# A change to a kernel

A Trainium2 kernel in raw Bass. Each change is traced through the code before it is run; then its result is given, and at the end why.

## The inputs

From the reference program:

~~~python
D_MODEL = 1024
BATCH = 1
SEQ = 256
DEPTH = 2
N_A_LAYERS = DEPTH // 2
N_B_LAYERS = DEPTH - N_A_LAYERS
N_DENSE = (DEPTH + 1) // 2
N_MOE = DEPTH // 2
HEAD_DIM = 64
N_HEADS = D_MODEL // HEAD_DIM
LORA_DECAY = 64
LORA_ICLR = 64
LORA_VRES = 32
LORA_GATE = 160
GN_EPS = 64e-5
LN_EPS = 1e-5
MOBA_BLOCK = 256
MOBA_TOPK = 3
QUERY_CHUNK = 64
D_FF = 2816
N_EXPERTS = 8
TOP_K_EXPERTS = 2
D_FF_EXPERT = 3584
DEEPNORM_ALPHA = (2.0 * DEPTH) ** 0.25
DEEPNORM_BETA = (8.0 * DEPTH) ** -0.25
GRID_W = 64
CTX_LEN = 256
EPS = 1e-6
NEG_INF = -1e30
NA_HEADS = 8
NA_HEAD_DIM = 64
NA_WIN_ROWS = 8
NA_WIN_COLS = 16
NA_WIDTH = NA_HEADS * NA_HEAD_DIM
ML_HEADS = 4
ML_HEAD_DIM = 128
ML_WIDTH = ML_HEADS * ML_HEAD_DIM
ML_CHUNK = 128
ML_CONV = 3
ML_GATES = 4 * ML_HEADS
EVEN_IN = 3 * NA_WIDTH + 4 * ML_WIDTH + ML_GATES
EVEN_OUT = NA_WIDTH + ML_WIDTH
MLA_HEADS = 16
MLA_NOPE = 64
MLA_ROPE = 32
MLA_V = 64
MLA_QK_DIM = MLA_NOPE + MLA_ROPE
MLA_Q_RANK = 256
MLA_KV_RANK = 128
def setup_inputs(seed=0):
    out = dict(first_inputs(seed))
    for name, value in second_inputs(seed + 1).items():
        if name != "x":
            out[name + "_2"] = value
    return out
def setup_inputs(seed=0):
    import zlib
    import numpy as np
    out = dict(_drawn_inputs(seed))
    spreads = {}
    factors = {'rwkv_decay_w1': 8.0,
     'rwkv_decay_w2': 8.0,
     'rwkv_iclr_a0': 5.005,
     'rwkv_iclr_a1': 4.636,
     'rwkv_iclr_a2': 4.84,
     'rwkv_k_k': 4.723,
     'rwkv_k_a': 4.995,
     'rwkv_gn_g': 4.918,
     'rwkv_gn_b': 8.0,
     'ffn_conv_b_2': 4.297,
     'ev_conv_b_2': 8.0,
     'ev_rpb_2': 8.0,
     'od_q_norm_g_2': 8.0,
     'od_kv_norm_g_2': 3.126}
    for name, (base, spread) in spreads.items():
        noise = np.random.default_rng([zlib.crc32(name.encode()), seed]).standard_normal(out[name].shape)
        drawn = base * np.exp(spread * noise) if base else spread * noise
        out[name] = jnp.asarray(drawn.astype(out[name].dtype))
    for name, factor in factors.items():
        out[name] = (out[name] * factor).astype(out[name].dtype)
    return out
~~~

## The kernel

This version passes the check below. Parts that the changes do not touch are left out, as marked.

~~~python
import math
from contextlib import ExitStack
import concourse.bass as bass
from concourse import mybir
F32 = mybir.dt.float32
U32 = mybir.dt.uint32
F32R = mybir.dt.float32r
ALU = mybir.AluOpType
ACT = mybir.ActivationFunctionType
AX = mybir.AxisListType.X
P = 128
D = 1024
KT = D // P
T = 256
TT = T // P
CH = 2048
# ... lines 17 to 24 left out
        self.h, self.n, self.base = handle, 0, 0
    def up(self, by=1):
        self.n += by
        return self.h, by
    def at(self, k):
        return self.h, self.base + k
    def now(self):
        return self.h, self.n
class Kern:
    def __init__(self, nc, ctx, ins, out):
        self.nc, self.ctx, self.i, self.out = nc, ctx, ins, out
# ... lines 36 to 38 left out
        self.landed = [sem(f"weights_landed{s}") for s in range(R)]
# ... lines 40 to 42 left out
        self.load = Sig(sem("small_loads"))
# ... lines 44 to 48 left out
        self.front = {n: Sig(sem(f"front_{n}")) for n in (
            "x_loaded", "low_loaded", "low2_loaded", "mix_loaded", "masks_loaded", "later_loaded", "low", "squashed",
            "mixed", "wide", "wide_read", "gate", "gate_read", "small", "kmod_made", "k_read", "summed", "floored",
            "rooted", "summed_g", "grown", "r_read", "bonus_in", "bonus_out", "x_read", "v_read")}
        self.wkv = {n: Sig(sem(f"wkv_{n}")) for n in (
            "w_made", "w_kept", "d_made", "d_kept", "side_made", "side_kept", "eyes", "zeros", "norm_ask",
            "norm_root", "norm_loaded")}
# ... lines 56 to 60 left out
        self.gating = {n: Sig(sem(f"gating_{n}")) for n in (
            "gated", "asked", "given", "summed", "u_made", "u_turned", "peaked", "peaks_back", "args_made", "tapped",
            "active", "rows_kept")}
        self.scan = {n: Sig(sem(f"scan_{n}")) for n in (
            "spread", "broad", "weights", "scored", "keyed", "added", "grown", "weighted", "summed", "scaled", "mixed",
            "read", "turned", "norm_ask", "norm_root", "normed", "flipped", "placed", "gain_in")}
        self.ps = [ctx.enter_context(nc.psum_tensor(f"bank{b}", [P, 512], F32)) for b in range(8)]
        self.plan, self.taken, self.issued, self.later = [], 0, 0, []
        self.ident = sb("ident", [P, P])
        self.ones = sb("ones", [P, P])
        self.junk = sb("junk", [P, 1])
        self.wide = sb("condition_wide", [P, KT, 32])
        self.nphase, self.uniq = 0, 0
    def sig(self, n):
        out = self.free_sigs[:n]
        for s in out:
            s.base = s.n
        return out
    def begin(self):
        self.nphase += 1
        for s in (self.used, self.dve, self.act, self.pool, self.load):
            s.base = s.n
        self.used.base = self.taken
        return self.nc.Block(f"phase{self.nphase}", no_gpsimd_drain=True)
# ... lines 85 to 89 left out
    def stream(self, sp):
        for dst, src in self.later:
            load(self, sp, dst, src)
        self.later = []
        while self.issued < min(self.taken + R, len(self.plan)):
            n = self.issued
            if n >= R:
                sp.wait_ge(self.used.h, n - R + 1)
            sp.dma_start(self.ring[:, n % R, :], self.plan[n]).then_inc(self.landed[n % R], 16)
            self.issued += 1
    def v(self, eng, ins, sig=None):
        s = sig or self.dve
        ins.then_inc(*s.up())
        eng.wait_ge(*s.now())
    def a(self, eng, ins, sig=None):
        s = sig or self.act
        ins.then_inc(*s.up())
        eng.wait_ge(*s.now())
    def g(self, eng, ins, sig=None):
# ... lines 109 to 111 left out
def scratch(K, st, *shapes):
    K.uniq += 1
    return [st.enter_context(K.nc.sbuf_tensor(f"s{K.uniq}_{n}", list(s), F32)) for n, s in enumerate(shapes)]
def load(K, eng, dst, src):
    eng.dma_start(dst, src).then_inc(*K.load.up(16))
def bc(ap, shape):
    return ap.broadcast_to(list(shape))
# ... lines 119 to 122 left out
        def _(pool):
            K.g(pool, nc.gpsimd.memset(K.ident[:, :], 0.0))
            K.g(pool, nc.gpsimd.memset(K.ones[:, :], 1.0))
            K.g(pool, nc.gpsimd.memset(K.wide[:, :, :], 0.0))
            K.g(pool, nc.gpsimd.affine_select(out=K.ident[:, :], in_=K.ident[:, :], compare_op=ALU.not_equal,
                                              fill=1.0, base=0, pattern=[[-1, P]], channel_multiplier=1))
        @block.sync
        def _(sp):
            K.stream(sp)
def load_phase(K, pairs):
    with K.begin() as block:
        @block.scalar
        def _(act):
            for dst, src in pairs:
                load(K, act, dst, src)
            act.wait_ge(*K.load.now())
class Split:
    def __init__(self, K, st, chunks, depth, rows=None):
        self.K, self.first, self.rows = K, K.taken, rows
# ... lines 142 to 144 left out
        self.hi, self.lo = new("w_high", 2 * depth, CH // 2), new("w_low", 2 * depth, CH // 2)
# ... lines 146 to 148 left out
        self.half, self.high, self.low = K.free_sigs[11:14]
# ... lines 150 to 153 left out
    def at(self, c, i):
        return c % self.depth * 2 + i
    def act(self, act, done):
        K = self.K
# ... lines 158 to 171 left out
        K = self.K
# ... lines 173 to 184 left out
def linear_cols(K, jobs, zero=None):
    nc = K.nc
    evac, zeroed = K.sig(2)
# ... lines 188 to 207 left out
            def _(pool):
                K.g(pool, nc.gpsimd.memset(zero, 0.0), zeroed)
        @block.scalar
        def _(act):
            n = 0
            if zero is not None:
                act.wait_ge(*zeroed.at(1))
            for x, chunks, fn in jobs:
                tok = x.shape[2]
                nb = tok // 256
                for c in range(chunks):
                    act.wait_ge(*K.used.at(n + 1))
                    for h in range(2):
                        o = K.ps[n % 3 * 2 + (h if nb == 2 else 0)][:, (0 if nb == 2 else h * tok):][:, 0:tok]
                        last = fn(act, c, h, o)
                    K.a(act, last, evac)
                    n += 1
        @block.sync
        def _(sp):
            K.stream(sp)
def mm_rows(K, pe, x, kts, first=True, final=True, banks=(0, 1, 2, 3), tts=TT):
# ... lines 229 to 239 left out
def linear_rows(K, x, kts, evac, tts=TT, after=None, sqrts=None, root_bufs=(), depth=2, loads=(), tail=None):
# ... lines 241 to 268 left out
            def _(act):
                for dst, src in loads:
                    load(K, act, dst, src)
                if depth:
                    parts.act(act, chunks)
                if sqrts:
                    roots(K, act, *sqrts, root_bufs)
                if tail:
                    tail[1](act)
            @block.vector
            def _(dve):
                if depth:
                    parts.dve(dve, chunks)
                if loads:
                    dve.wait_ge(*K.load.now())
                dve.wait_ge(*K.used.at(chunks))
                if tail:
                    tail[2](dve)
                for tt in range(0 if tail else tts):
                    for h in range(2):
                        K.v(dve, evac(dve, tt, h, K.ps[tt * 2 + h][:, :]))
                if after:
                    after(dve)
            @block.sync
            def _(sp):
                K.stream(sp)
def to_cols(K, rows, cols, tiles, tts=TT, evac=None, width=P, zero=None):
    nc = K.nc
    done, read = K.sig(2)
    jobs = [(tt, j) for tt in range(tts) for j in range(tiles)]
    with K.begin() as block:
        @block.tensor
        def _(pe):
            for n, (tt, j) in enumerate(jobs):
                if n % 4 == 0 and n >= 32:
                    pe.wait_ge(*read.at(n // 4 - 7))
                last = nc.tensor.transpose(K.ps[n // 4 % 8][0:width, n % 4 * P:n % 4 * P + P],
                                           rows(tt, j), K.ident[:, :])
                if n % 4 == 3 or n == len(jobs) - 1:
                    last.then_inc(*done.up())
        @block.scalar
        def _(act):
            for n, (tt, j) in enumerate(jobs):
                if n % 4 == 0:
                    act.wait_ge(*done.at(n // 4 + 1))
                src = K.ps[n // 4 % 8][0:width, n % 4 * P:n % 4 * P + P]
                last = evac(j, tt, src) if evac else nc.scalar.activation(cols(j, tt), src, ACT.Copy)
                if n % 4 == 3 or n == len(jobs) - 1:
                    last.then_inc(*read.up())
            act.wait_ge(*read.now())
        if zero is not None:
            @block.gpsimd
            def _(pool):
                K.g(pool, nc.gpsimd.memset(zero, 0.0))
        @block.sync
        def _(sp):
            K.stream(sp)
def roots(K, act, ask, given, bufs):
    for n, buf in enumerate(bufs):
        act.wait_ge(*ask.at(n + 1))
        K.nc.scalar.activation(buf, buf, ACT.Sqrt).then_inc(*given.up())
def rsqrt(K, dve, ins, buf, sqrts):
    ask, given = sqrts
    K.v(dve, ins, ask)
    dve.wait_ge(*given.at(ask.n - ask.base))
    K.v(dve, K.nc.vector.reciprocal(buf, buf))
def layer_norm(K, dve, z, out, small, g, b, width, groups, eps, sqrts):
    nc = K.nc
    st, mv, rs = small
# ... lines 338 to 350 left out
def gated_hidden(K, st, x, hid, chunks, conv=None):
# ... lines 352 to 448 left out
        def _(sp):
            K.stream(sp)
def rwkv_front(K, units, cols, bones, hsel, bonus, dstate, edge, loads):
    nc, i = K.nc, K.i
    V, A = nc.vector, nc.scalar
    S = K.front
    unit = lambda n, pat="p (j t) -> p j t", **kw: units[:, n, :].rearrange(pat, **kw)
    w0, a0, k_k, k_a, r_k = (cols[:, n, :] for n in range(5))
    xx, vr, gr = unit(0, j=KT), unit(0, j=TT), unit(1, j=TT)
    rT, kT, aT, dec = (unit(n, j=KT) for n in (2, 3, 4, 5))
# ... lines 459 to 461 left out
    AR = units[:, 12:14, :].rearrange("p u (j c a t) -> p (u j) c a t", j=KT // 2, c=TT, a=2)
# ... lines 463 to 467 left out
    def up(ins, name):
        return ins.then_inc(S[name].h, 1)
    def at(name, n):
        return S[name].h, n
# ... lines 472 to 671 left out
            def _(sp):
                fetch(sp, "x_loaded", (xT[:, :, :], i["x_cols"]))
                fetch(sp, "low_loaded", (w1s[:, :, :], i["decay_w1"]), (a1s[:, :, :], i["iclr_a1"]),
                      (g1s[:, :, :], i["gate_g1"]))
                fetch(sp, "low2_loaded", (w2s[:, :], i["decay_w2"]), (a2s[:, :], i["iclr_a2"]),
                      (g2a[:, :], i["gate_g2"][0:P, :]), (g2b[:, :], i["gate_g2"][P:160, :]))
                K.stream(sp)
# ... lines 679 to 682 left out
        S = lambda *s: scratch(K, st, *s)
        units, = S([P, 14, CH])
        unit = lambda n, pat="p (j t) -> p j t", **kw: units[:, n, :].rearrange(pat, **kw)
        cols, = S([P, 5, KT])
# ... lines 687 to 701 left out
        project_residual_norm(K, st, yT, KT, xr, h1, 0, depth=1, loads=[(xr, i["x_rows"])])
def project_residual_norm(K, st, hT, kts, x, out, n, depth=2, loads=()):
# ... lines 704 to 711 left out
        for tt in range(TT):
            z = out[:, tt, :].unsqueeze(1)
            layer_norm(K, dve, z, z, (st_, mv, rs), g[:, :], b[:, :], D, 1, 1e-5, sqrts)
    linear_rows(K, hT, range(kts), evac, after=after, sqrts=sqrts, root_bufs=[rs[:, :]] * TT,
                depth=depth, loads=loads)
def wkv(K, AR, Bt, Kt, vr, G0, G1, G2, G3, Dm, DTs, Wm, tri, level, Brow, Krow, Sbd, dstate, bones, yr, gr, bonus, gg, gb, small):
    nc = K.nc
    V = nc.vector
    S = K.wkv
    XV, SV = AR[:, :, 0, 0, :], AR[:, :, 0, 1, :]
    G = (G0, G1, G2, G3)
    def up(ins, name):
        return ins.then_inc(S[name].h, 1)
# ... lines 725 to 895 left out
        def _(pool):
            for buf in (G2, G1, G3):
                up(nc.gpsimd.memset(buf[:, :, :], 0.0), "zeros")
            pool.wait_ge(S["zeros"].h, 3)
# ... lines 900 to 1032 left out
        def _(sp):
            K.stream(sp)
def attention(K, st, units, outs, room=None):
    nc = K.nc
    V = nc.vector
    N, NG = len(units), len(outs)
    width = lambda u: units[u][1].shape[1]
# ... lines 1040 to 1042 left out
    scored, ready, expd, turned, copied, applied, divided, flipped, landed = K.sig(9)
# ... lines 1044 to 1132 left out
        def _(sp):
            K.stream(sp)
# ... lines 1135 to 1141 left out
def causal_attention(K, h2, h3):
    i = K.i
    with ExitStack() as st:
        hT, kT, oT = scratch(K, st, *[[P, KT, T]] * 3)
        qT, = scratch(K, st, [P, 16, T])
        vr, mask = scratch(K, st, [P, TT, D], [P, P])
        K.uniq += 1
        one, low = (st.enter_context(K.nc.sbuf_tensor(f"s{K.uniq}_{n}", [P, P], F32R)) for n in ("one", "causal"))
# ... lines 1150 to 1159 left out
        units, outs = [], []
        for half in range(2):
# ... lines 1162 to 1188 left out
    V = nc.vector
# ... lines 1190 to 1192 left out
        rt, lg, cmp_, eq, rank, gates, e8, m8, nm, low = scratch(
            K, st, [P, KT, NE], [P, TT, NE], [P, TT, NE, NE], [P, TT, NE, NE], [P, TT, NE], [P, TT, NE],
            [P, TT, NE], [P, TT, NE], [P, TT], [P, NE, NE])
# ... lines 1196 to 1251 left out
            def _(act):
                K.a(act, nc.scalar.activation(K.wide[:, :, 0:2], cT[:, :, :], ACT.Silu))
                act.wait_ge(*req.at(1))
                K.a(act, nc.scalar.activation(e8[:, :, :], e8[:, :, :], ACT.Exp), got)
            @block.sync
            def _(sp):
                K.stream(sp)
# ... lines 1259 to 1262 left out
            def _(pe):
                n = pe.value_load(flag[0:1, 0:1], min_val=0, max_val=T)
                with pe.If(n > CAP):
                    dense[0](pe)
                with pe.Else():
                    routed[0](pe)
            @block.scalar
            def _(act):
                n = act.value_load(flag[0:1, 0:1], min_val=0, max_val=T)
                with act.If(n > CAP):
                    dense[1](act)
                with act.Else():
                    routed[1](act)
            @block.vector
            def _(dve):
                n = dve.value_load(flag[0:1, 0:1], min_val=0, max_val=T)
                with dve.If(n > CAP):
                    dense[2](dve)
                with dve.Else():
                    routed[2](dve)
# ... lines 1283 to 1302 left out
    V = nc.vector
    sg, hrow, hidT = scratch(K, st, [P, TT, 512], [P, TT, 512], [P, 4, T])
    gated, hready, added, tready, turned = K.dense_gated, K.dense_hid, K.dense_added, K.dense_flipped, K.dense_turned
# ... lines 1306 to 1379 left out
def routed_experts(K, h3, acc, gates, slot, iota, st):
    nc = K.nc
    V = nc.vector
# ... lines 1383 to 1389 left out
    S = K.routed
# ... lines 1391 to 1394 left out
    gate, up, flip = K.ps[0][0:CAP, :], K.ps[1][0:CAP, :], K.ps[4][:, 0:4 * CAP]
# ... lines 1396 to 1473 left out
        for half in range(2):
# ... lines 1475 to 1530 left out
    def vector(dve):
# ... lines 1532 to 1558 left out
        def turned(n):
# ... lines 1560 to 1593 left out
        for half in range(2):
# ... lines 1595 to 1598 left out
T2 = 2 * T
EPS = 1e-6
def adaln(K, x4, coef, grow, hT, loads):
    nc, i = K.nc, K.i
    V = nc.vector
    S = K.begun
    for s in S.values():
        s.base = s.n
    tokens, gains, norm_ask, norm_root, normed, squared, summed, rooted, ready, turned, placed = (S[n] for n in (
        "tokens", "gains", "norm_ask", "norm_root", "normed", "squared", "summed", "rooted", "ready", "turned", "placed"))
    with ExitStack() as st:
# ... lines 1610 to 1612 left out
        junk, root, diag = scratch(K, st, [P, D], [P, 4], [P, 4, P])
        hotted, gread, copied, done = K.sig(4)
        with K.begin() as block:
# ... lines 1616 to 1644 left out
            def _(pe):
                def spread(n):
                    l, p = divmod(n, 6)
                    pe.wait_ge(*copied.at(2 * n + 2))
# ... lines 1649 to 1664 left out
                def turn(tt):
                    pe.wait_ge(*ready.at(tt + 1))
                    for q in range(2):
# ... lines 1668 to 1673 left out
                        last.then_inc(*turned.up())
                for b in range(26):
                    if b < 24:
                        if b >= 2:
                            pe.wait_ge(*copied.at(b - 1))
# ... lines 1679 to 1696 left out
            def _(dve):
# ... lines 1698 to 1707 left out
                dve.wait_ge(*squared.at(4))
                K.v(dve, V.tensor_scalar(root[:, :], root[:, :], 1.0 / D, EPS, ALU.mult, ALU.add), summed)
                dve.wait_ge(*rooted.at(1))
# ... lines 1711 to 1714 left out
                for tt in range(4):
                    for q in range(2):
                        dve.wait_ge(*turned.at(2 * tt + q + 1))
# ... lines 1718 to 1720 left out
                dve.wait_ge(*K.load.now())
                row = 0
                for l in range(2):
                    for n in range(2):
                        dve.wait_ge(*done.at(6 * l + 3 * n + 3))
                        for who in range(2 - l):
# ... lines 1727 to 1732 left out
                            K.v(dve, V.tensor_tensor(grow[:, row, :], grow[:, row, :], gng[:, 2 * l + n, :], ALU.mult))
                            row += 1
                    m = K.ps[5 * l][:, 0:64].rearrange("p (q j w) -> p q j w", q=4, w=2)
                    for n in range(2):
                        for who in range(2):
                            K.v(dve, V.tensor_tensor(coef[:, l, n, who, 1, :], m[:, 2 * n, :, who], ab[:, l, 2 * n, :],
                                                     ALU.add))
                            s = coef[:, l, n, who, 0, :]
                            K.v(dve, V.tensor_tensor(s, m[:, 2 * n + 1, :, who], ab[:, l, 2 * n + 1, :], ALU.add))
                            K.v(dve, V.scalar_tensor_tensor(s, s, 1.0, ng[:, l, 2 * n, :], ALU.add, ALU.mult))
                    if l == 0:
                        dve.wait_ge(*placed.at(8))
                        for who in range(2):
                            for j in range(KT):
                                h = hT[:, j, who * T:(who + 1) * T]
                                last = V.tensor_scalar(h, h, coef[:, 0, 0, who, 0, j:j + 1], coef[:, 0, 0, who, 1, j:j + 1],
                                                       ALU.mult, ALU.add)
                        K.v(dve, last)
            @block.sync
            def _(sp):
                sp.dma_start(g[:, :], i["ln_g"][3].partition_broadcast(P)).then_inc(*gains.up(16))
                sp.dma_start(b_[:, :], i["ln_b"][3].partition_broadcast(P)).then_inc(*gains.up(16))
                sp.dma_start(x4[:, TT:2 * TT, :], i["ctx_rows"]).then_inc(*tokens.up(16))
                for dst, src in [(ab[:, :, :, :], i["ada_b_cols"]), (ng[:, :, :, :], i["norm_g_cols"])] + loads:
                    load(K, sp, dst, src)
                for n in range(4):
# ... lines 1759 to 1785 stand in the diff
    S = K.passing
    for s in S.values():
        s.base = s.n
    squared, summed, rooted, renewed, summed2, squared2, rooted2, ready, turned, placed = (S[n] for n in (
        "squared", "summed", "rooted", "renewed", "summed2", "squared2", "rooted2", "ready", "turned", "placed"))
    halves, root, root2, diag = scratch(K, st, [P, 4, 2], [P, 4], [P, 4], [P, 2, P])
    junk, scaled = room
    hT, coef = nxt or (None, None)
    def tensor(pe):
        if not nxt:
            return
        for tt in range(tts):
            pe.wait_ge(*ready.at(tt + 1))
            for b in range(2):
                for m in range(4):
                    j = 4 * b + m
                    last = nc.tensor.matmul(K.ps[2 * tt + b][:, m * P:(m + 1) * P], x[:, tt, j * P:(j + 1) * P],
                                            diag[:, tt % 2, :], start=True, stop=True)
                last.then_inc(*turned.up())
    def scalar(act):
        def square(tt):
            for h in range(2):
                n = 2 * tt + h
                if n >= 2:
                    act.wait_ge(*squared.at(n - 1))
                elif tt == 0 and h == 0:
                    act.wait_ge(*K.used.now())
                nc.scalar.activation(junk[:, h, :], K.ps[n][:, :], ACT.Square, accum_out=halves[:, tt, h:h + 1])\
                    .then_inc(*squared.up())
        def square2(tt):
            act.wait_ge(*renewed.at(tt + 1))
            act.wait_ge(*squared.at(min(2 * tt + 6, 2 * tts)))
            if tt:
                act.wait_ge(*squared2.at(tt))
            nc.scalar.activation(junk[:, 0:2, :].rearrange("p h n -> p (h n)"), x[:, tt, :], ACT.Square,
                                 accum_out=root2[:, tt:tt + 1]).then_inc(*squared2.up())
        def place(tt):
            act.wait_ge(*turned.at(2 * tt + 1))
# ... lines 1824 to 1827 left out
        for tt in range(min(2, tts)):
            square(tt)
        for s in range(tts + (2 if nxt else 0)):
            if s < tts:
                act.wait_ge(*summed.at(s + 1))
                nc.scalar.activation(root[:, s:s + 1], root[:, s:s + 1], ACT.Sqrt).then_inc(*rooted.up())
# ... lines 1834 to 1837 left out
            if nxt:
                if 0 <= s - 1 < tts:
                    act.wait_ge(*summed2.at(s))
                    nc.scalar.activation(root2[:, s - 1:s], root2[:, s - 1:s], ACT.Sqrt).then_inc(*rooted2.up())
# ... lines 1842 to 1845 left out
        if nxt:
            act.wait_ge(*placed.at(tts))
    def vector(dve):
        def total(tt):
            dve.wait_ge(*squared.at(2 * tt + 2))
# ... lines 1851 to 1854 left out
        for s in range(tts + (2 if nxt else 0)):
            if s + 1 < tts:
                total(s + 1)
            if s < tts:
                r = root[:, s:s + 1]
                dve.wait_ge(*rooted.at(s + 1))
# ... lines 1861 to 1872 left out
            if nxt and 0 <= s - 1 < tts:
                if s >= 3:
                    dve.wait_ge(*turned.at(2 * (s - 2)))
# ... lines 1876 to 1878 left out
            if nxt and s >= 2:
                tt = s - 2
                dve.wait_ge(*turned.at(2 * tt + 2))
# ... lines 1882 to 1886 left out
def conv_ffn(K, x, tts, hT, conv, gates, room, nxt=None):
# ... lines 1888 to 1892 left out
def even_layer(K, x4, hT, gates, nxt):
    nc, i = K.nc, K.i
    V = nc.vector
    with ExitStack() as st:
        units, = scratch(K, st, [P, 9, CH])
        inner = st.enter_context(ExitStack())
# ... lines 1899 to 1906 left out
        K.later = [(b5[64 * (qr % 2):64 * (qr % 2) + 64, h, qr // 2, :, :],
                    i["rpb"][h, 7 - qr:11 - qr, :, :].rearrange("r q k -> q r k")) for qr in range(4) for h in range(8)]
# ... lines 1909 to 1915 left out
        keep = lambda dst, f=1.0: lambda act, c, h, o: nc.scalar.activation(dst[:, 2 * c + h, :], o, ACT.Copy, scale=f)
        linear_cols(K, [(hT, 2, keep_apart(K, naq, 64 ** -0.5)), (hT, 2, keep(nak)), (hT, 4, keep(raw))],
                    zero=naq[:, :, :])
        G8, lf, tmp, bb, tot, u8 = scratch(K, inner, [P, 2, 4, 2, 4], *[[P, 2, 4, 4]] * 5)
# ... lines 1920 to 1927 left out
        linear_rows(K, yT, range(KT), None, tts=4, depth=1, tail=lambda s: passage(
            K, s, x4, 4, gates, nxt, (one(2, t=512)[:, 0:2, :], units[:, 3, 0:D])))
def mlstm_gates(K, hT, outs, raw, spare, bias, window, gate, conv, tri, G8, lf, tmp, bb, tot, u8, args, SEQ):
    nc = K.nc
    V = nc.vector
    (gw, gb), (cw, cb) = gate, conv
    S = K.gating
    for s in S.values():
        s.base = s.n
    gated, asked, given, summed, u_made, u_turned, peaked, peaks_back, args_made, tapped, active, kept = (
        S[n] for n in ("gated", "asked", "given", "summed", "u_made", "u_turned", "peaked", "peaks_back", "args_made",
                       "tapped", "active", "rows_kept"))
    taps = [spare[:, n * T2:(n + 1) * T2] for n in range(2)]
    run = [spare[0:16, 2 * T2 + n * 384:2 * T2 + (n + 1) * 384].rearrange("p (d t) -> p d t", d=2) for n in range(2)]
    diag = spare[0:16, 2 * T2 + 768:2 * T2 + 800].rearrange("p (d c) -> p d c", d=2)
# ... lines 1943 to 2055 left out
            def keep(m):
                act.wait_ge(*K.used.at(2 * m + 2))
                for tt in range(4):
                    last = nc.scalar.activation(outs[m][:, tt, :], K.ps[tt][:, :], ACT.Sigmoid if m == 2 else ACT.Copy)
                K.a(act, last, kept)
# ... lines 2061 to 2077 left out
        def _(sp):
            K.stream(sp)
def neighbourhood(K, q, k, v, bias, yT, room):
    units, outs = [], []
    for tt in range(4):
        keys = range(tt // 2 * 2, 4)
# ... lines 2084 to 2089 left out
def mlstm(K, cqk, vrow, gate, hrow, yT, hT, naq, units, u8, args, mask, SEQ):
    nc = K.nc
    V = nc.vector
    S = K.scan
    for s in S.values():
        s.base = s.n
# ... lines 2096 to 2115 left out
    later, never, decay, write, negmu = (args[:, n] for n in range(5))
    cols = lambda tt: slice(tt * P, (tt + 1) * P)
    head = lambda h: slice(h * P, (h + 1) * P)
    with K.begin() as block:
        @block.tensor
        def _(pe):
# ... lines 2122 to 2140 left out
            def grow(k):
# ... lines 2142 to 2194 left out
        def _(dve):
# ... lines 2196 to 2202 left out
            def state(k):
                for d in range(2):
                    for h in range(4):
                        src = K.ps[3 + 2 * ((k - 1) % 2) + d][:, head(h)]
# ... lines 2207 to 2246 left out
            for k in range(3):
                dve.wait_ge(*turned.at(2 if k < 2 else 4))
# ... lines 2249 to 2273 left out
            dve.wait_ge(*rooted.at(1))
# ... lines 2275 to 2283 left out
        def _(act):
            def rows(i):
                for d in range(2):
                    if i >= 2:
                        act.wait_ge(*broad.at(2 * i + d - 3))
                    for h in range(4):
                        last = nc.scalar.activation(diag[:, i % 2, d, head(h)], K.ident[:, :], ACT.Copy,
                                                    scale=negmu[:, d, step[i][d], h:h + 1])
# ... lines 2292 to 2305 left out
            weight(2)
            weight(3)
            for i in range(4):
                act.wait_ge(*scaled.at(i + 1))
                for h in range(4):
                    last = nc.scalar.activation(hrow[:, order[i], head(h)], K.ps[3][:, head(h)], ACT.Copy,
                                                scale=den[:, 0, h:h + 1])
                last.then_inc(*mixed.up())
            act.wait_ge(*ask.at(1))
            nc.scalar.activation(rs, rs, ACT.Sqrt).then_inc(*rooted.up())
            for i in range(4):
                act.wait_ge(*flipped.at(i + 1))
                nc.scalar.activation(yT[:, 4:8, cols(order[i])], K.ps[i][:, :].rearrange("p (h t) -> p h t", h=4), ACT.Copy)\
                    .then_inc(*placed.up())
            act.wait_ge(*placed.now())
        @block.sync
# ... lines 2322 to 2424 stand in the diff
                units += [(qT[0:QK, h, qt * P:(qt + 1) * P], kT[0:QK, h, :],
# ... lines 2426 to 2447 stand in the diff
    room = (grow[:, 0, :].rearrange("p (h n) -> p h n", h=2), grow[:, 1, :])
# ... lines 2449 to 2457 stand in the diff
        @block.sync
        def _(sp):
            sp.dma_start(K.out.rearrange("o (t p) d -> p (o t) d", p=P), rows[:, 0:TT, :]).then_inc(*K.load.up(16))
            sp.wait_ge(*K.load.now())
def build(nc, i, out):
    with ExitStack() as ctx:
        K = Kern(nc, ctx, i, out)
        plan = K.plan
        chunks = lambda name, *r: plan.extend(i[name][n] for n in range(*(r or (i[name].shape[0],))))
        chunks("w_rkv_cols", 4, 8)
        chunks("w_rkv_cols", 0, 4)
        chunks("w_rkv_rows")
        chunks("rwkv_w_out")
        chunks("ffn_w_in")
        chunks("ffn_w_down")
        chunks("moba_qk")
# ... lines 2474 to 2485 left out
        x4 = ctx.enter_context(nc.sbuf_tensor("x4", [P, 2 * TT, D], F32))
# ... lines 2487 to 2510 left out
def shape_constants(np):
# ... lines 2512 to 2518 left out
    rope = np.stack([np.cos(angle), np.sin(angle)], 1).reshape(TT, P, 2, 2, 8).transpose(1, 0, 2, 3, 4)
# ... lines 2520 to 2603 left out
~~~

## The check

Each version is built for the chip and then run in the instruction-level simulator with its race detector on. The run must end, and the outputs must be finite and agree with the reference within bounds. A version can fail by a data race, a semaphore race, a deadlock, NaN or inf, wrong values, a read of memory that it has not written, or a refusal by the build. The simulator fills memory that was never written with NaN and refuses most reads of bytes that still belong to an earlier tile.

## Change 1, to the kernel above

~~~diff
--- before.py
+++ after.py
@@ -1759,27 +1759,6 @@
                     load(K, sp, grb[:, n, :], i["ada_b_gates"][n].partition_broadcast(P))
                     load(K, sp, gng[:, n, :], i["norm_g_gates"][n].partition_broadcast(P))
                 K.stream(sp)
-def rms_phase(K, st, srcs, finish):
-    nc = K.nc
-    width = srcs[0].shape[1]
-    junk, ss = scratch(K, st, [P, width], [P, len(srcs)])
-    sqd, ask, given = K.sig(3)
-    with K.begin() as block:
-        @block.scalar
-        def _(act):
-            for n, src in enumerate(srcs):
-                K.a(act, nc.scalar.activation(junk[:, :], src, ACT.Square, accum_out=ss[:, n:n + 1]), sqd)
-            roots(K, act, ask, given, [ss[:, n:n + 1] for n in range(len(srcs))])
-        @block.vector
-        def _(dve):
-            for n in range(len(srcs)):
-                dve.wait_ge(*sqd.at(n + 1))
-                r = ss[:, n:n + 1]
-                rsqrt(K, dve, nc.vector.tensor_scalar(r, r, 1.0 / width, EPS, ALU.mult, ALU.add), r, (ask, given))
-                finish(dve, n, r)
-        @block.sync
-        def _(sp):
-            K.stream(sp)
 def passage(K, st, x, tts, gates, nxt, room):
     nc = K.nc
     V = nc.vector
@@ -2322,103 +2301,211 @@
         def _(sp):
             sp.dma_start(mg, K.i["ev_ml_norm_g"].partition_broadcast(P)).then_inc(*gain_in.up(16))
             K.stream(sp)
-def odd_layer(K, x4, hT, gates, nxt, room):
+def latent(K, st, hT, wkv, wq, ups, ckvT, cqT, kT, qT, vr, H, QK):
+    nc, i = K.nc, K.i
+    V = nc.vector
+    S = K.latent
+    for s in S.values():
+        s.base = s.n
+    (first_in, table_in, up_in, kv_made, q_made, squared, ask, rooted, copied, spun, kv_diag, q_diag, kv_turned, kv_kept,
+     rope_turned, q_turned, q_kept, wide, wide_kept, key, key_kept, value, value_kept, turned, flipped, landed, landed_v) = (
+        S[n] for n in (
+            "first_in", "table_in", "up_in", "kv_made", "q_made", "squared", "ask", "rooted", "copied", "spun", "kv_diag",
+            "q_diag", "kv_turned", "kv_kept", "rope_turned", "q_turned", "q_kept", "wide", "wide_kept", "key", "key_kept",
+            "value", "value_kept", "turned", "flipped", "landed", "landed_v"))
+    wuk, wuv, wuq = ups
+    g, ckv, cq, rope, t4, rt = scratch(K, st, [P, 3], [P, 4, 160], [P, TT, T], [P, TT, 2, 2, 8], [P, 4, H * 8],
+                                       [P, 6])
+    diag = kT[:, 13, 0:TT * P].rearrange("p (t n) -> p t n", t=TT)
+    kdiag = kT[:, 12, :].rearrange("p (t n) -> p t n", t=4)
+    qr = hT.rearrange("p k t -> p (k t)")[:, 0:TT * H * QK].rearrange("p (t n) -> p t n", t=TT)
+    kvs = lambda tt: K.ps[1 + tt // 2][:, tt % 2 * 160:tt % 2 * 160 + 160]
+    qs = lambda tt: K.ps[0][:, tt * T:(tt + 1) * T]
+    key_bank = lambda h: (6, 7, 4)[h % 3]
+    value_bank = lambda n: (3, 0, 1, 2)[n % 4]
+    cols = lambda tt: slice(tt * P, (tt + 1) * P)
+    with K.begin() as block:
+        @block.tensor
+        def _(pe):
+            def keys(h0, h1):
+                for h in range(h0, h1):
+                    if h >= 3:
+                        pe.wait_ge(*key_kept.at(h - 2))
+                    nc.tensor.matmul(K.ps[key_bank(h)][0:64, :], wuk[:, h * 64:(h + 1) * 64], ckvT[:, :],
+                                     start=True, stop=True).then_inc(*key.up())
+            def queries(tt):
+                for b in range(3):
+                    for k in range(2):
+                        last = nc.tensor.matmul(K.ps[b][:, :], cqT[:, k, cols(tt)], wuq[:, k, b * 512:(b + 1) * 512],
+                                                start=(k == 0), stop=(k == 1))
+                    last.then_inc(*wide.up())
+            def values(n):
+                pe.wait_ge(*(wide_kept.at(6) if n < 4 else value_kept.at(n - 3)))
+                tt, b = divmod(n, 2)
+                nc.tensor.matmul(K.ps[value_bank(n)][:, :], ckvT[:, cols(tt)], wuv[:, b * 512:(b + 1) * 512],
+                                 start=True, stop=True).then_inc(*value.up())
+            pe.wait_ge(*K.load.now())
+            for tt in range(4):
+                for k in range(KT):
+                    last = nc.tensor.matmul(kvs(tt), hT[:, k, cols(tt)], wkv[:, k, :], start=(k == 0), stop=(k == KT - 1))
+                last.then_inc(*kv_made.up())
+            pe.wait_ge(*first_in.at(16))
+            for tt in range(TT):
+                for k in range(KT):
+                    last = nc.tensor.matmul(qs(tt), hT[:, k, cols(tt)], wq[:, k, :], start=(k == 0), stop=(k == KT - 1))
+                last.then_inc(*q_made.up())
+            pe.wait_ge(*kv_diag.at(1))
+            for tt in range(4):
+                last = nc.tensor.matmul(K.ps[4][:, cols(tt)], ckv[:, tt, 0:P], kdiag[:, tt, :], start=True, stop=True)
+            last.then_inc(*kv_turned.up())
+            pe.wait_ge(*spun.at(1))
+            for tt in range(4):
+                last = nc.tensor.transpose(K.ps[5][0:32, cols(tt)], ckv[:, tt, P:160], K.ident[:, :])
+            last.then_inc(*rope_turned.up())
+            pe.wait_ge(*up_in.at(48))
+            pe.wait_ge(*kv_kept.at(1))
+            keys(0, 3)
+            pe.wait_ge(*q_diag.at(1))
+            for tt in range(TT):
+                for j in range(2):
+                    last = nc.tensor.matmul(K.ps[3][:, j * T + tt * P:j * T + tt * P + P], cq[:, tt, j * P:(j + 1) * P],
+                                            diag[:, tt, :], start=True, stop=True)
+            last.then_inc(*q_turned.up())
+            keys(3, 5)
+            pe.wait_ge(*q_kept.at(1))
+            pe.wait_ge(*copied.at(6))
+            queries(0)
+            keys(5, 8)
+            pe.wait_ge(*wide_kept.at(3))
+            queries(1)
+            keys(8, 11)
+            for n in range(8):
+                values(n)
+                if n < 5:
+                    keys(11 + n, 12 + n)
+            pe.wait_ge(*value_kept.at(8))
+            pe.wait_ge(*key_kept.at(16))
+            for n in range(8):
+                tt, j0 = n // 4, n % 4 * 4
+                if n % 4 == 0:
+                    pe.wait_ge(*turned.at(tt + 1))
+                if n == 5:
+                    pe.wait_ge(*landed.at(1))
+                for j in range(4):
+                    last = nc.tensor.transpose(K.ps[n][0:QK, cols(j)], qr[:, tt, (j0 + j) * QK:(j0 + j + 1) * QK],
+                                               K.ident[:, :])
+                last.then_inc(*flipped.up())
+        @block.vector
+        def _(dve):
+            def rotate(x, table, n):
+                t = [t4[:, m, 0:8 * n].rearrange("p (n e) -> p n e", n=n) for m in range(4)]
+                for ax in range(2):
+                    lo, hi = x[:, :, 16 * ax:16 * ax + 8], x[:, :, 16 * ax + 8:16 * ax + 16]
+                    cos, sin = table(0, ax), table(1, ax)
+                    for m, (a, b) in enumerate(((lo, cos), (hi, sin), (lo, sin), (hi, cos))):
+                        last = V.tensor_tensor(t[m], a, b, ALU.mult)
+                    K.v(dve, last)
+                    V.tensor_tensor(lo, t[0], t[1], ALU.subtract)
+                    last = V.tensor_tensor(hi, t[2], t[3], ALU.add)
+                    K.v(dve, last)
+            def rooting(a, b, width, n):
+                K.v(dve, V.tensor_scalar(rt[:, a:b], rt[:, a:b], 1.0 / width, EPS, ALU.mult, ALU.add), ask)
+                dve.wait_ge(*rooted.at(n))
+                K.v(dve, V.reciprocal(rt[:, a:b], rt[:, a:b]))
+            for tt in range(4):
+                dve.wait_ge(*kv_made.at(tt + 1))
+                K.v(dve, V.tensor_copy(ckv[:, tt, :], kvs(tt)), copied)
+            dve.wait_ge(*squared.at(4))
+            rooting(0, 4, P, 1)
+            for tt in range(4):
+                last = V.tensor_scalar(kdiag[:, tt, :], K.ident[:, :], rt[:, tt:tt + 1], None, ALU.mult)
+            K.v(dve, last, kv_diag)
+            dve.wait_ge(*table_in.at(32))
+            rotate(ckv[:, 0:TT, P:160], lambda f, ax: rope[:, :, f, ax, :], TT)
+            K.v(dve, V.memset(K.junk[:, :], 0.0), spun)
+            for tt in range(TT):
+                dve.wait_ge(*q_made.at(tt + 1))
+                K.v(dve, V.tensor_copy(cq[:, tt, :], qs(tt)), copied)
+            dve.wait_ge(*squared.at(6))
+            rooting(4, 6, T, 2)
+            for tt in range(TT):
+                last = V.tensor_scalar(diag[:, tt, :], K.ident[:, :], rt[:, 4 + tt:5 + tt], None, ALU.mult)
+            K.v(dve, last, q_diag)
+            for tt in range(TT):
+                for b in range(3):
+                    dve.wait_ge(*wide.at(3 * tt + b + 1))
+                    K.v(dve, V.tensor_copy(qr[:, tt, b * 512:(b + 1) * 512], K.ps[b][:, :]), wide_kept)
+                rotate(qr[:, tt, :].rearrange("p (h e) -> p h e", h=H)[:, :, 64:96],
+                       lambda f, ax: bc(rope[:, tt, f, ax, :].unsqueeze(1), [P, H, 8]), H)
+                K.v(dve, V.memset(K.junk[:, :], 0.0), turned)
+            for n in range(8):
+                dve.wait_ge(*value.at(n + 1))
+                K.v(dve, V.tensor_copy(vr[:, n // 2, n % 2 * 512:n % 2 * 512 + 512], K.ps[value_bank(n)][:, :]), value_kept)
+            for n in range(1, 8, 2):
+                dve.wait_ge(*flipped.at(n + 1))
+                K.v(dve, V.tensor_scalar(qT[0:QK, n % 4 * 4:n % 4 * 4 + 4, cols(n // 4)],
+                                         K.ps[n][0:QK, :].rearrange("p (j t) -> p j t", j=4), QK ** -0.5, None, ALU.mult),
+                    landed_v)
+        @block.scalar
+        def _(act):
+            def keep(h0, h1):
+                for h in range(h0, h1):
+                    act.wait_ge(*key.at(h + 1))
+                    nc.scalar.activation(kT[0:64, h, :], K.ps[key_bank(h)][0:64, :], ACT.Copy).then_inc(*key_kept.up())
+            for tt in range(4):
+                act.wait_ge(*kv_made.at(tt + 1))
+                nc.scalar.activation(kT[:, 14, cols(tt)], kvs(tt)[:, 0:P], ACT.Square, accum_out=rt[:, tt:tt + 1])\
+                    .then_inc(*squared.up())
+            act.wait_ge(*ask.at(1))
+            nc.scalar.activation(rt[:, 0:4], rt[:, 0:4], ACT.Sqrt).then_inc(*rooted.up())
+            for tt in range(TT):
+                act.wait_ge(*q_made.at(tt + 1))
+                nc.scalar.activation(kT[:, 15, tt * T:(tt + 1) * T], qs(tt), ACT.Square, accum_out=rt[:, 4 + tt:5 + tt])\
+                    .then_inc(*squared.up())
+            act.wait_ge(*table_in.at(32))
+            act.wait_ge(*kv_turned.at(1))
+            nc.scalar.activation(ckvT[:, :], K.ps[4][:, :], ACT.Copy, scale=g[:, 2:3]).then_inc(*kv_kept.up())
+            act.wait_ge(*ask.at(2))
+            nc.scalar.activation(rt[:, 4:6], rt[:, 4:6], ACT.Sqrt).then_inc(*rooted.up())
+            keep(0, 3)
+            act.wait_ge(*q_turned.at(1))
+            for j in range(2):
+                last = nc.scalar.activation(cqT[:, j, :], K.ps[3][:, j * T:(j + 1) * T], ACT.Copy, scale=g[:, j:j + 1])
+            last.then_inc(*q_kept.up())
+            keep(3, 16)
+            act.wait_ge(*rope_turned.at(1))
+            for tt in range(4):
+                last = nc.scalar.activation(kT[64:96, :, cols(tt)], bc(K.ps[5][0:32, cols(tt)].unsqueeze(1), [32, H, P]),
+                                            ACT.Copy)
+            last.then_inc(*landed.up())
+            for n in range(0, 8, 2):
+                act.wait_ge(*flipped.at(n + 1))
+                nc.scalar.activation(qT[0:QK, n % 4 * 4:n % 4 * 4 + 4, cols(n // 4)],
+                                     K.ps[n][0:QK, :].rearrange("p (j t) -> p j t", j=4), ACT.Copy, scale=QK ** -0.5)\
+                    .then_inc(*landed.up())
+            act.wait_ge(*landed.now())
+        @block.sync
+        def _(sp):
+            sp.dma_start(wq, i["od_w_dq"]).then_inc(*first_in.up(16))
+            sp.dma_start(g[:, :], i["od_norm_g"]).then_inc(*table_in.up(16))
+            sp.dma_start(rope[:, :, :, :, :], i["rope"]).then_inc(*table_in.up(16))
+            sp.dma_start(wuk, i["od_w_uk"]).then_inc(*up_in.up(16))
+            sp.dma_start(wuq[:, :, :], i["od_w_uq"]).then_inc(*up_in.up(16))
+            sp.dma_start(wuv, i["od_w_uv"]).then_inc(*up_in.up(16))
+            K.stream(sp)
+def odd_layer(K, x4, hT, wkv, gates, nxt, room):
     nc, i = K.nc, K.i
     V = nc.vector
     H, QK = 16, 96
     with ExitStack() as st:
-        kT, qT, vr = scratch(K, st, [P, H, T2], [P, H, T], [P, 4, D])
-        cqT, ckvT, oT, g = scratch(K, st, [P, 2, T], [P, T2], [P, KT, T], [P, 3])
+        oT, = scratch(K, st, [P, KT, T])
+        inner = st.enter_context(ExitStack())
+        kT, qT, vr = scratch(K, inner, [P, H, T2], [P, H, T], [P, 4, D])
+        cqT, ckvT = scratch(K, inner, [P, 2, T], [P, T2])
         with ExitStack() as st1:
-            wkv, wq = scratch(K, st1, [P, KT, 160], [P, KT, T])
-            ckv, cq, rope, t4 = scratch(K, st1, [P, 4, 160], [P, TT, T], [P, TT, 2, 2, 8], [P, 4, 2, 8])
-            load_phase(K, [(wkv[:, :, :], i["od_w_dkv"]), (wq[:, :, :], i["od_w_dq"]), (g[:, :], i["od_norm_g"]),
-                           (rope[:, :, :, :, :], i["rope"])])
-            low, = K.sig(1)
-            with K.begin() as block:
-                @block.tensor
-                def _(pe):
-                    for tt in range(4):
-                        for w, b, n in ((wkv, tt, 160), (wq, 4 + tt, T))[:2 if tt < TT else 1]:
-                            for k in range(KT):
-                                last = nc.tensor.matmul(K.ps[b][:, 0:n], hT[:, k, tt * P:(tt + 1) * P], w[:, k, :],
-                                                        start=(k == 0), stop=(k == KT - 1))
-                    last.then_inc(*low.up())
-                @block.vector
-                def _(dve):
-                    dve.wait_ge(*low.at(1))
-                    for tt in range(4):
-                        K.v(dve, V.tensor_copy(ckv[:, tt, :], K.ps[tt][:, 0:160]))
-                        if tt < TT:
-                            K.v(dve, V.tensor_copy(cq[:, tt, :], K.ps[4 + tt][:, 0:T]))
-                            rotate(K, dve, ckv[:, tt, 128:160].unsqueeze(1), rope[:, tt], t4)
-                @block.sync
-                def _(sp):
-                    K.stream(sp)
-            for t, n, w in ((ckv, 4, P), (cq, TT, T)):
-                with ExitStack() as s2:
-                    rms_phase(K, s2, [t[:, tt, 0:w] for tt in range(n)], lambda dve, m, r, t=t, w=w: K.v(
-                        dve, V.tensor_scalar(t[:, m, 0:w], t[:, m, 0:w], r, None, ALU.mult)))
-            to_cols(K, lambda tt, j: ckv[:, tt, 0:P], None, 1, tts=4, evac=lambda j, tt, src: nc.scalar.activation(
-                ckvT[:, tt * P:(tt + 1) * P], src, ACT.Copy, scale=g[:, 2:3]))
-            to_cols(K, lambda tt, j: cq[:, tt, j * P:(j + 1) * P], None, 2, evac=lambda j, tt, src: nc.scalar.activation(
-                cqT[:, j, tt * P:(tt + 1) * P], src, ACT.Copy, scale=g[:, j:j + 1]))
-            to_cols(K, lambda tt, j: ckv[:, tt, P:160], None, 1, tts=4, width=32,
-                    evac=lambda j, tt, src: nc.scalar.activation(
-                        kT[64:96, :, tt * P:(tt + 1) * P], bc(src.unsqueeze(1), [32, H, P]), ACT.Copy))
-        with ExitStack() as st1:
-            wuk, wuv, wuq = scratch(K, st1, [P, D], [P, D], [P, 2, H * QK])
-            qr = hT.rearrange("p k t -> p (k t)")[:, 0:TT * H * QK].rearrange("p (t n) -> p t n", t=TT)
-            rope, t4 = scratch(K, st1, [P, TT, 2, 2, 8], [P, 4, H * 8])
-            load_phase(K, [(wuk[:, :], i["od_w_uk"]), (wuv[:, :], i["od_w_uv"]), (wuq[:, :, :], i["od_w_uq"]),
-                           (rope[:, :, :, :, :], i["rope"])])
-            kd, kr, vd, qd = K.sig(4)
-            with K.begin() as block:
-                @block.tensor
-                def _(pe):
-                    for h in range(H):
-                        if h >= 2:
-                            pe.wait_ge(*kr.at(h - 1))
-                        nc.tensor.matmul(K.ps[h % 2][0:64, :], wuk[:, h * 64:(h + 1) * 64], ckvT[:, :],
-                                         start=True, stop=True).then_inc(*kd.up())
-                    for tt in range(4):
-                        for b in range(2):
-                            n = 2 * tt + b
-                            if n >= 3:
-                                pe.wait_ge(*vd.at(n - 2))
-                            nc.tensor.matmul(K.ps[2 + n % 3][:, :], ckvT[:, tt * P:(tt + 1) * P],
-                                             wuv[:, b * 512:(b + 1) * 512], start=True, stop=True).then_inc(*qd.up())
-                    for tt in range(TT):
-                        for b in range(3):
-                            n = 3 * tt + b
-                            if n >= 3:
-                                pe.wait_ge(*vd.at(8 + n - 2))
-                            for k in range(2):
-                                last = nc.tensor.matmul(K.ps[5 + b][:, :], cqT[:, k, tt * P:(tt + 1) * P],
-                                                        wuq[:, k, b * 512:(b + 1) * 512], start=(k == 0), stop=(k == 1))
-                            last.then_inc(*qd.up())
-                @block.scalar
-                def _(act):
-                    for h in range(H):
-                        act.wait_ge(*kd.at(h + 1))
-                        nc.scalar.activation(kT[0:64, h, :], K.ps[h % 2][0:64, :], ACT.Copy).then_inc(*kr.up())
-                    act.wait_ge(*kr.now())
-                @block.vector
-                def _(dve):
-                    for n in range(14):
-                        dve.wait_ge(*qd.at(n + 1))
-                        dst, src = ((vr[:, n // 2, n % 2 * 512:n % 2 * 512 + 512], 2 + n % 3) if n < 8 else
-                                    (qr[:, (n - 8) // 3, (n - 8) % 3 * 512:(n - 8) % 3 * 512 + 512], 5 + (n - 8) % 3))
-                        K.v(dve, V.tensor_copy(dst, K.ps[src][:, :]), vd)
-                    for tt in range(TT):
-                        rotate(K, dve, qr[:, tt, :].rearrange("p (h e) -> p h e", h=H)[:, :, 64:96], rope[:, tt],
-                               t4[:, :, :])
-                @block.sync
-                def _(sp):
-                    K.stream(sp)
-            to_cols(K, lambda tt, j: qr[:, tt, j * QK:(j + 1) * QK], None, H, width=QK,
-                    evac=lambda j, tt, src: nc.scalar.activation(qT[0:QK, j, tt * P:(tt + 1) * P], src, ACT.Copy,
-                                                                 scale=QK ** -0.5))
+            wuq, = scratch(K, st1, [P, 2, H * QK])
+            wuk, wuv = (qT[:, 4 * n:4 * n + 4, :].rearrange("p h t -> p (h t)") for n in range(2))
+            latent(K, st1, hT, wkv, oT[:, :, :], (wuk, wuv, wuq), ckvT, cqT, kT, qT, vr, H, QK)
         units, outs = [], []
         for half in range(2):
             for qt in range(TT):
@@ -2426,22 +2513,15 @@
                            [vr[:, b, h * 64:(h + 1) * 64] for b in range(4)], None) for h in range(8 * half, 8 * half + 8)]
                 outs.append(oT[:, 4 * half:4 * half + 4, qt * P:(qt + 1) * P])
         with ExitStack() as st1:
-            attention(K, st1, units, outs)
+            attention(K, st1, units, outs, (hT[:, 0:4, :], hT[:, 4:8, :]))
+        inner.close()
         linear_rows(K, oT, range(KT), None, depth=1, tail=lambda s: passage(K, s, x4, TT, gates, nxt, room))
-def rotate(K, dve, x, table, tmp):
-    V = K.nc.vector
-    n = x.shape[1]
-    for ax in range(2):
-        lo, hi = x[:, :, 16 * ax:16 * ax + 8], x[:, :, 16 * ax + 8:16 * ax + 16]
-        cos, sin = (bc(table[:, f, ax, :].unsqueeze(1), [P, n, 8]) for f in range(2))
-        t = [tmp[:, m].rearrange("p a b -> p (a b)")[:, 0:8 * n] if len(tmp.shape) == 4 else tmp[:, m, 0:8 * n]
-             for m in range(4)]
-        t = [a.rearrange("p (n e) -> p n e", n=n) for a in t]
-        for m, (a, b) in enumerate(((lo, cos), (hi, sin), (lo, sin), (hi, cos))):
-            K.v(dve, V.tensor_tensor(t[m], a, b, ALU.mult))
-        K.v(dve, V.tensor_tensor(lo, t[0], t[1], ALU.subtract))
-        K.v(dve, V.tensor_tensor(hi, t[2], t[3], ALU.add))
 def second_stack(K, x4):
+    over = [*K.front.values(), *K.wkv.values()]
+    K.latent = dict(zip((
+        "first_in", "table_in", "up_in", "kv_made", "q_made", "squared", "ask", "rooted", "copied", "spun", "kv_diag",
+        "q_diag", "kv_turned", "kv_kept", "rope_turned", "q_turned", "q_kept", "wide", "wide_kept", "key", "key_kept",
+        "value", "value_kept", "turned", "flipped", "landed", "landed_v"), over))
     coef, grow, hT = scratch(K, K.ctx, [P, 2, 2, 2, 2, KT], [P, 6, D], [P, KT, T2])
     cw, cb = scratch(K, K.ctx, [P, 2, 2 * FC // P, 3], [P, 2, 2 * FC // P])
     half = hT[:, :, :].rearrange("p k t -> p (k t)")[:, 0:KT * T].rearrange("p (k t) -> p k t", k=KT)
@@ -2449,9 +2529,11 @@
     adaln(K, x4, coef, grow, hT, [(cw[:, l], K.i["ffn_conv_w"][l]) for l in range(2)]
           + [(cb[:, l], K.i["ffn_conv_b"][l]) for l in range(2)])
     even_layer(K, x4, hT[:, :, :], [grow[:, 0, :], grow[:, 1, :]], (hT, coef[:, 0, 1]))
+    wkv, = scratch(K, K.ctx, [P, KT, 160])
+    K.later = [(wkv[:, :, :], K.i["od_w_dkv"])]
     conv_ffn(K, x4, 4, hT[:, :, :], (cw[:, 0], cb[:, 0]), [grow[:, 2, :], grow[:, 3, :]], room,
              (hT, coef[:, 1, 0]))
-    odd_layer(K, x4, hT[:, :, :], [grow[:, 4, :]], (half, coef[:, 1, 1]), room)
+    odd_layer(K, x4, hT[:, :, :], wkv[:, :, :], [grow[:, 4, :]], (half, coef[:, 1, 1]), room)
     conv_ffn(K, x4, TT, half, (cw[:, 1], cb[:, 1]), [grow[:, 5, :]], room)
 def store_rows(K, rows):
     with K.begin() as block:
~~~

### Trace

1. Hunks in order.
   - `rms_phase` is removed.
   - `odd_layer` loses its `load_phase` calls, projection block, two rms phases, `to_cols` calls and expansion block. One block, `latent`, replaces them. It uses all eight banks and 27 semaphores. `wkv` arrives as an argument, `wq` sits in `oT`, `wuk`/`wuv` sit in `qT`, the diagonals and junk sit in `kT`, and `qr` sits in `hT`.
   - `attention` receives two halves of `hT` as room, and `inner.close()` precedes the output projection.
   - Global `rotate` is removed.
   - `second_stack` builds `K.latent` over `K.front` and `K.wkv`, allocates `wkv`, and queues its load in `K.later`.

2. Does `wkv` land before use? `stream` issues `K.later` in the next block, inside `conv_ffn`, through `K.load.up(16)`. The PE in `latent` opens with `pe.wait_ge(*K.load.now())`, which names the full count. This closes.

3. Are the borrowed weights safe? `wuk` is `qT[:, 0:4, :]`, 4*256 = 1024 columns, and `wuv` is heads 4 to 7. `up_in.at(48)` covers three DMAs of 16. The first write to `qT` follows `flipped.at(1)`, and the PE issues that transpose after `value_kept.at(8)` and `key_kept.at(16)`. `wq` in `oT` is written again only by `attention`. No overlap here.

4. Places in `kT`. `kdiag` is head 12. ACT writes `kT[0:64, 12, :]` at key 12, after its own `kv_turned.at(1)`. `diag` is head 13, written again after `q_turned.at(1)`. Heads 14 and 15 hold Square junk, ordered before `keep` through `squared`, DVE, `ask.at(1)` and `ask.at(2)`. All four close.

5. `qr` needs 2*1536 = 3072 of 4096 columns of `hT`. DVE writes it after `wide.at(1)`, which follows every projection matmul that reads `hT`. `queries(0)` waits for `copied.at(6)`, and `q_diag` implies `squared.at(6)`, so banks 0 to 2 have been read. Trip tt=1 waits for `wide_kept.at(3)`. `values(0)` waits for `wide_kept.at(6)`, and `values(7)` for `value_kept.at(4)`, which frees bank 2. These hold if the counters start level.

6. Keys: h=3 waits for `key_kept.at(1)` and reuses bank 6. h=15 waits for 13 and reuses bank 6 after key 12. Key 2 uses bank 4 after `kv_kept.at(1)`. Flip n=5 waits for `landed.at(1)`, the rope read of bank 5. ACT runs `keep(3, 16)` before the rope, while for those keys the PE waits for no `landed`. No cycle.

7. Arithmetic: `ckv` as stationary with `kdiag` as moving gives the transpose with each token scaled by its root, and `g` is applied per output partition. The rotation multiplies the same four pairs. `t4[:, m, 0:16]` serves TT=2 and 0:128 serves H. Values agree with the removed chain.

8. Space: `oT` 8 KiB, `kT` 32, `qT` 16, `vr` 16, `cqT` and `ckvT` 4, `wuq` 12, latent scratch about 7, `wkv` 5, about 100 KiB. The removed form needed about 98 at its second stage. The growth is small, but `wkv` also adds 5 KiB to `conv_ffn`, whose total cannot be formed from the printed lines.

9. Do the borrowed semaphores start level? `front` has 26 names and `wkv` 11. Latent takes 27: all of `front` plus `w_made`. `first_in` is `x_loaded`, `table_in` is `low_loaded`, and `up_in` is `low2_loaded`. `latent` sets `s.base = s.n`. But the helper in the front is `return ins.then_inc(S[name].h, 1)`, and the one in `wkv` is the same: neither calls `s.up()`, so `n` stays at 0 while the hardware count rises.

10. Consequence by number: `kv_made` is `mix_loaded`, and `copied` is `mixed`. `at(k)` returns `base + k`, which is k. If no clear or count update stands in left-out lines, `x_loaded` already holds its old loads when the PE does `first_in.at(16)`. The wait passes at once and the matmul reads `wq` while the SP's DMA still writes `oT`. `fetch` and the end of the front are left out, so the correction cannot be excluded. No printed line makes it, and the change adds none.

11. Who shares a PSUM bank in the first projections? `kvs(tt)` is `K.ps[1 + tt // 2]` at column 0 or 160. For tt=0 the PE increments `kv_made` to 1 and goes straight on to tt=1 in bank 1, columns 160:320, all 128 partitions. Does a wait separate it from the readers of tt=0? The only PE wait before that loop is on `K.load`, and none is inside it.

12. At `kv_made` 1, DVE runs `V.tensor_copy(ckv[:, 0, :], kvs(0))` and ACT runs the Square on `kvs(0)[:, 0:P]`. Both read bank 1 in every quadrant, with nothing between them. The Trainium skill's PSUM page states that any two different engines in one bank and quadrant collide, disjoint columns and two reads included. tt=2 and 3 repeat this in bank 2. `qs(0)` and `qs(1)` repeat it in bank 0, behind `q_made`. The bytes are disjoint or only read, so a detector working by bytes alone would stay silent.

13. The removed form gave each tile its own bank and one `low` increment after all of them, so no engine read while the PE wrote. That protection went with the block.

14. Weighing: steps 2 to 8 close. Step 12 is unordered sharing of a bank on every schedule. Step 10 gives an unordered read of `wq` under the printed counters. Both would be met as a race at the opening of `latent`. Doubt remains over an unseen count update and over how bank sharing is judged. The forecast is a data race, held with moderate confidence.

Verdict before the run: it fails with a data race (chance of passing: 42 in 100).

### Result

The version failed with a data race.

~~~text
PsumBankConflict: PSUM bank conflict (core 0): Activation READ(bank1) and the earlier PE WRITE(bank1) both use PSUM bank 1, partitions 0-31, and nothing orders them: the earlier instruction is PE instruction #10628 and engine Activation is only synchronized with PE instructions through #10626.
Prior Instruction I-21332 :  PE Matmult out=[dt.float32@bank1_set:[[512, 128], [1, 160]]] in=[dt.float32@s49_0_set+160:[[1280, 128], [1, 160]], dt.float32@s32_2_set+512:[[4096, 128], [1, 128]]] start_tensor_calc=False stop_tensor_calc=False tile_size=(128, 128) tile_position=(0, 0) 
Current Instruction I-21646 : ACT Activation wait:S[front_mix_loaded]>=1 out=[dt.float32@s56_0_set+7168:[[8192, 128], [1, 128]], dt.float32@s59_5_set:[[6, 128], [1, 1]]] in=[dt.float32@bank1_set:[[512, 128], [1, 128]], 0, 1, 0] func=ActivationFunctionType.Square  update:S[front_later_loaded]++1
~~~

## Trying a fix

Steps 9 and 10 found it. The PE write in the message is tile 0, k=1 (`+160`, `+512`), so `S[front_mix_loaded]>=1`, which is `kv_made.at(1)`, passed on an old count. Counted signals must replace `over`. Steps 11 and 12's bank sharing is mended too.

~~~diff
--- before.py
+++ after.py
@@ -2320,6 +2320,6 @@
     kdiag = kT[:, 12, :].rearrange("p (t n) -> p t n", t=4)
     qr = hT.rearrange("p k t -> p (k t)")[:, 0:TT * H * QK].rearrange("p (t n) -> p t n", t=TT)
-    kvs = lambda tt: K.ps[1 + tt // 2][:, tt % 2 * 160:tt % 2 * 160 + 160]
-    qs = lambda tt: K.ps[0][:, tt * T:(tt + 1) * T]
+    kvs = lambda tt: K.ps[(1, 2, 6, 7)[tt]][:, 0:160]
+    qs = lambda tt: K.ps[3 * tt][:, 0:T]
     key_bank = lambda h: (6, 7, 4)[h % 3]
     value_bank = lambda n: (3, 0, 1, 2)[n % 4]
@@ -2454,12 +2454,12 @@
                     nc.scalar.activation(kT[0:64, h, :], K.ps[key_bank(h)][0:64, :], ACT.Copy).then_inc(*key_kept.up())
             for tt in range(4):
-                act.wait_ge(*kv_made.at(tt + 1))
-                nc.scalar.activation(kT[:, 14, cols(tt)], kvs(tt)[:, 0:P], ACT.Square, accum_out=rt[:, tt:tt + 1])\
+                act.wait_ge(*copied.at(tt + 1))
+                nc.scalar.activation(kT[:, 14, cols(tt)], ckv[:, tt, 0:P], ACT.Square, accum_out=rt[:, tt:tt + 1])\
                     .then_inc(*squared.up())
             act.wait_ge(*ask.at(1))
             nc.scalar.activation(rt[:, 0:4], rt[:, 0:4], ACT.Sqrt).then_inc(*rooted.up())
             for tt in range(TT):
-                act.wait_ge(*q_made.at(tt + 1))
-                nc.scalar.activation(kT[:, 15, tt * T:(tt + 1) * T], qs(tt), ACT.Square, accum_out=rt[:, 4 + tt:5 + tt])\
+                act.wait_ge(*copied.at(tt + 5))
+                nc.scalar.activation(kT[:, 15, tt * T:(tt + 1) * T], cq[:, tt, :], ACT.Square, accum_out=rt[:, 4 + tt:5 + tt])\
                     .then_inc(*squared.up())
             act.wait_ge(*table_in.at(32))
@@ -2518,5 +2518,6 @@
         linear_rows(K, oT, range(KT), None, depth=1, tail=lambda s: passage(K, s, x4, TT, gates, nxt, room))
 def second_stack(K, x4):
-    over = [*K.front.values(), *K.wkv.values()]
+    over = [K.begun["tokens"], K.begun["gains"], K.scan["gain_in"], *K.gating.values(),
+            *(s for n, s in K.scan.items() if n != "gain_in")]
     K.latent = dict(zip((
         "first_in", "table_in", "up_in", "kv_made", "q_made", "squared", "ask", "rooted", "copied", "spun", "kv_diag",
~~~

Three DMA signals, twelve of `gating` and eighteen of `scan` give 33 for 27 names, and their printed increments go through `up`. Six projections get six banks, reused only after `kv_diag` or `q_diag`. ACT squares the SBUF copies, so DVE alone reads those banks. The wait on `copied` closes no cycle. The risk lies in left-out increments of the lent signals, an alias of `begun`, and a later fault in `attention` or in space; success is likelier than not. Chance of passing: 77 in 100.

The patched version passed the check.

The run confirms that these counts and banks pass the check; the patched version was not run on a chip. That the lent signals have no uncounted increment in left-out lines, and that `begun` aliases none of them, was a guess; the pass goes with it. The patch cures the fault and keeps the merged block. ACT's squares now wait for DVE's copies, so that overlap is given up. No run tested the bank hunks alone, so they are not proven.

## Why change 1 failed

The deciding rule comes from the code: a wait must count from the semaphore's true value. Before the change these waits used signals from `K.sig`, advanced by `up()`, and `load_phase` waited for its own loads. A chip would be harmed: the stale wait passes there too, and the PSUM page states that two engines in one bank and quadrant at once raise `PSUM_COLLISION`, mostly with wrong data for the reader.

The trace in hindsight. The outcome was reached mainly by another cause. Step 12 leaned on tt=1 sharing bank 1, while the reported write belongs to tt=0. Steps 9 and 10 had the mechanism, applied it to `first_in.at(16)` and left it open over left-out lines; the result settles it for `mix_loaded`. Step 3 is false in "`up_in.at(48)` covers three DMAs of 16": `low2_loaded` has base 0 and very likely holds 64 from four earlier loads, so the wait covers none. Step 4's "All four close" has the same gap: `kv_turned`, `q_turned`, `squared` and `ask` are the front's `gate_read`, `k_read`, `later_loaded` and `low`, so those waits order the places in `kT` only if these counts start level, which the step does not check. Step 14 repeats this in "Steps 2 to 8 close". Step 12's sharing stands in the failing code by the PSUM page, though unreported; the patched version has neither fault. The 27 names, banks and key waits recount correctly, the waits only if the counts start level.

To carry over. When a change reuses semaphores from an earlier phase, check that the count from which the new base is taken equals the semaphore's true value, because every earlier increment advanced it or because the two were set level again. When a message names a pair, decode its offsets to the loop trip before choosing between causes.
